# Lifetime of the group-phase channel buffer and the source of the first output-gate blocks at the phase 1 to phase 2 boundary

A Trainium2 kernel in raw Bass, reviewed for correctness before it was run.

## The reference

~~~python
import math
import jax, jax.numpy as jnp
from jax import lax
import numpy as np
D_MODEL = 1024
BATCH = 1
SEQ = 512
DEPTH = 1
NSA_HEADS = 16
NSA_KV_GROUPS = 4
NSA_Q_PER_GROUP = NSA_HEADS // NSA_KV_GROUPS
NSA_HEAD_DIM = 64
CMP_BLOCK = 32
CMP_STRIDE = 16
CMP_HIDDEN = 4 * NSA_HEAD_DIM
SEL_BLOCK = 64
SEL_TOPK = 8
WINDOW = 512
Q_BLOCK = 64
SSM_D_INNER = 2 * D_MODEL
SSM_HEAD_DIM = 64
SSM_HEADS = SSM_D_INNER // SSM_HEAD_DIM
SSM_GROUPS = 4
SSM_STATE = 128
SSM_CONV = 4
SSM_CHUNK = 128
FFN_HIDDEN = 2816
FFN_CONV = 3
Q_W = NSA_HEADS * NSA_HEAD_DIM
KV_W = NSA_KV_GROUPS * NSA_HEAD_DIM
NSA_GATE_W = 3 * NSA_HEADS
SSM_BC_W = SSM_GROUPS * SSM_STATE
SSM_XBC_W = SSM_D_INNER + 2 * SSM_BC_W
IN_SIZES = (Q_W, KV_W, KV_W, KV_W, KV_W, KV_W, KV_W, NSA_GATE_W, SSM_D_INNER, SSM_XBC_W, SSM_HEADS, D_MODEL, D_MODEL)
IN_W = Q_W + 6 * KV_W + NSA_GATE_W + SSM_D_INNER + SSM_XBC_W + SSM_HEADS + 2 * D_MODEL
EPS = 1e-6
NEG_INF = -1e30
kernel_name = 'hybrid_nsa_ssd_convglu_block'
def rms_norm(x, w):
    xf = x.astype(jnp.float32)
    y = xf * lax.rsqrt(jnp.mean(xf * xf, axis=-1, keepdims=True) + EPS)
    return (y * w.astype(jnp.float32)).astype(x.dtype)
def causal_depthwise_conv(x, w, b):
    width = w.shape[0]
    y = lax.conv_general_dilated(x, w[:, None, :].astype(x.dtype), window_strides=(1,),
                                 padding=[(width - 1, 0)], dimension_numbers=('NWC', 'WIO', 'NWC'),
                                 feature_group_count=x.shape[-1])
    return y + b.astype(x.dtype)
def split_columns(u, sizes):
    return jnp.split(u, np.cumsum(sizes)[:-1].tolist(), axis=-1)
def alibi_slopes():
    h = jnp.arange(1, NSA_HEADS + 1, dtype=jnp.float32)
    return jnp.exp2(-8.0 * h / NSA_HEADS).reshape(NSA_KV_GROUPS, NSA_Q_PER_GROUP)
def masked_softmax(s, mask):
    return jax.nn.softmax(jnp.where(mask, s, NEG_INF), axis=-1)
def compress_blocks(kv, tok_idx, pe, w1, w2):
    blk = kv[:, tok_idx] + pe[None, None, :, None, :].astype(kv.dtype)
    b, nc = blk.shape[:2]
    flat = jnp.transpose(blk, (0, 1, 3, 2, 4)).reshape(b, nc, NSA_KV_GROUPS, CMP_BLOCK * NSA_HEAD_DIM)
    return jax.nn.silu(flat @ w1) @ w2
def nsa_mixer(q, k_cmp, v_cmp, k_sel, v_sel, k_win, v_win, g_branch,
              q_gain, k_gain, pe_k, pe_v, wk1, wk2, wv1, wv2):
    b, s = q.shape[:2]
    G, R, dh = NSA_KV_GROUPS, NSA_Q_PER_GROUP, NSA_HEAD_DIM
    f32 = jnp.float32
    q = rms_norm(q.reshape(b, s, G, R, dh), q_gain) * (dh ** -0.5)
    q = jnp.transpose(q, (0, 2, 3, 1, 4))
    def kv_heads(u):
        return u.reshape(b, s, G, dh)
    nc = (s - CMP_BLOCK) // CMP_STRIDE + 1
    cmp_start = jnp.arange(nc) * CMP_STRIDE
    tok_idx = cmp_start[:, None] + jnp.arange(CMP_BLOCK)[None, :]
    cmp_end = cmp_start + CMP_BLOCK - 1
    kc = rms_norm(compress_blocks(kv_heads(k_cmp), tok_idx, pe_k, wk1, wk2), k_gain[0]).transpose(0, 2, 1, 3)
    vc = compress_blocks(kv_heads(v_cmp), tok_idx, pe_v, wv1, wv2).transpose(0, 2, 1, 3)
    nb = s // SEL_BLOCK
    n_sel = min(SEL_TOPK, nb)
    ks = rms_norm(kv_heads(k_sel), k_gain[1]).transpose(0, 2, 1, 3).reshape(b, G, nb, SEL_BLOCK, dh)
    vs = kv_heads(v_sel).transpose(0, 2, 1, 3).reshape(b, G, nb, SEL_BLOCK, dh)
    blk_start = jnp.arange(nb) * SEL_BLOCK
    overlap = ((cmp_start[:, None] <= blk_start[None, :] + SEL_BLOCK - 1)
               & (cmp_end[:, None] >= blk_start[None, :])).astype(f32)
    pad = ((0, 0), (0, 0), (WINDOW, 0), (0, 0))
    kw = jnp.pad(rms_norm(kv_heads(k_win), k_gain[2]).transpose(0, 2, 1, 3), pad)
    vw = jnp.pad(kv_heads(v_win).transpose(0, 2, 1, 3), pad)
    slopes = alibi_slopes()[None, :, :, None, None]
    nqb = s // Q_BLOCK
    q_blocks = jnp.moveaxis(q.reshape(b, G, R, nqb, Q_BLOCK, dh), 3, 0)
    gates = jax.nn.sigmoid(g_branch.astype(f32)).reshape(b, nqb, Q_BLOCK, G, R, 3)
    g_blocks = jnp.transpose(gates, (1, 0, 3, 4, 2, 5))
    bi = jnp.arange(b)[:, None, None, None]
    gi = jnp.arange(G)[None, :, None, None]
    def attend_block(args):
        qb, gb, i = args
        start = i * Q_BLOCK
        t = start + jnp.arange(Q_BLOCK)
        s_c = jnp.einsum('bgrqd,bgcd->bgrqc', qb, kc).astype(f32)
        d_c = t[:, None] - cmp_end[None, :]
        vis_c = d_c >= 0
        p_c = masked_softmax(s_c - slopes * d_c, vis_c) * jnp.any(vis_c, axis=-1, keepdims=True)
        o_c = jnp.einsum('bgrqc,bgcd->bgrqd', p_c.astype(vc.dtype), vc)
        imp = jnp.einsum('bgrqc,cj->bgqj', p_c, overlap)
        cur = t // SEL_BLOCK
        j = jnp.arange(nb)[None, :]
        forced = (j == 0) | (j == cur[:, None]) | (j == cur[:, None] - 1)
        causal_blk = j * SEL_BLOCK <= t[:, None]
        score = jnp.where(forced, jnp.inf, jnp.where(causal_blk, imp, -jnp.inf))
        _, idx = lax.top_k(score, n_sel)
        k_g = ks[bi, gi, idx].reshape(b, G, Q_BLOCK, n_sel * SEL_BLOCK, dh)
        v_g = vs[bi, gi, idx].reshape(b, G, Q_BLOCK, n_sel * SEL_BLOCK, dh)
        pos = (idx[..., None] * SEL_BLOCK + jnp.arange(SEL_BLOCK)).reshape(b, G, Q_BLOCK, n_sel * SEL_BLOCK)
        d_s = (t[:, None] - pos)[:, :, None]
        s_s = jnp.einsum('bgrqd,bgqkd->bgrqk', qb, k_g).astype(f32)
        p_s = masked_softmax(s_s - slopes * d_s, d_s >= 0)
        o_s = jnp.einsum('bgrqk,bgqkd->bgrqd', p_s.astype(v_g.dtype), v_g)
        k_w = lax.dynamic_slice_in_dim(kw, start, Q_BLOCK + WINDOW, axis=2)
        v_w = lax.dynamic_slice_in_dim(vw, start, Q_BLOCK + WINDOW, axis=2)
        pos_w = start - WINDOW + jnp.arange(Q_BLOCK + WINDOW)
        d_w = t[:, None] - pos_w[None, :]
        vis_w = (d_w >= 0) & (d_w < WINDOW) & (pos_w[None, :] >= 0)
        s_w = jnp.einsum('bgrqd,bgkd->bgrqk', qb, k_w).astype(f32)
        p_w = masked_softmax(s_w - slopes * d_w, vis_w)
        o_w = jnp.einsum('bgrqk,bgkd->bgrqd', p_w.astype(v_w.dtype), v_w)
        return gb[..., 0:1] * o_c + gb[..., 1:2] * o_s + gb[..., 2:3] * o_w
    o = lax.map(attend_block, (q_blocks, g_blocks, jnp.arange(nqb)))
    return jnp.transpose(o, (1, 0, 4, 2, 3, 5)).reshape(b, s, NSA_HEADS * dh).astype(v_cmp.dtype)
def segsum(a):
    n = a.shape[-1]
    a_rep = jnp.broadcast_to(a[..., :, None], a.shape + (n,))
    a_rep = jnp.where(jnp.tril(jnp.ones((n, n), bool), -1), a_rep, 0.0)
    seg = jnp.cumsum(a_rep, axis=-2)
    return jnp.where(jnp.tril(jnp.ones((n, n), bool), 0), seg, -jnp.inf)
def ssd_chunked(x, dt, a, bm, cm):
    b, s = x.shape[:2]
    nc, L, G, E = s // SSM_CHUNK, SSM_CHUNK, SSM_GROUPS, SSM_HEADS // SSM_GROUPS
    f32 = jnp.float32
    x = x.reshape(b, nc, L, G, E, SSM_HEAD_DIM).astype(f32)
    dt = dt.reshape(b, nc, L, G, E)
    xdt = x * dt[..., None]
    a_dt = jnp.transpose(dt * a.reshape(G, E), (0, 3, 4, 1, 2))
    bm = bm.reshape(b, nc, L, G, SSM_STATE).astype(f32)
    cm = cm.reshape(b, nc, L, G, SSM_STATE).astype(f32)
    a_cum = jnp.cumsum(a_dt, axis=-1)
    decay_mat = jnp.exp(segsum(a_dt))
    cb = jnp.einsum('bclgn,bcsgn->bgcls', cm, bm)
    y_diag = jnp.einsum('bgecls,bcsgep->bclgep', cb[:, :, None] * decay_mat, xdt)
    decay_states = jnp.exp(a_cum[..., -1:] - a_cum)
    states = jnp.einsum('bclgn,bgecl,bclgep->bcgepn', bm, decay_states, xdt)
    chunk_decay = jnp.exp(a_cum[..., -1])
    def step(h, inp):
        st, dec = inp
        return dec[..., None, None] * h + st, h
    h0 = jnp.zeros((b, G, E, SSM_HEAD_DIM, SSM_STATE), f32)
    _, prev = lax.scan(step, h0, (jnp.moveaxis(states, 1, 0), jnp.moveaxis(chunk_decay, 3, 0)))
    prev = jnp.moveaxis(prev, 0, 1)
    y_off = jnp.einsum('bclgn,bcgepn,bgecl->bclgep', cm, prev, jnp.exp(a_cum))
    return (y_diag + y_off).reshape(b, s, SSM_HEADS, SSM_HEAD_DIM)
def ssd_mixer(z, xbc, dt_raw, conv_w, conv_b, dt_bias, a_log, d_skip, norm_w):
    b, s = z.shape[:2]
    f32 = jnp.float32
    xbc = jax.nn.silu(causal_depthwise_conv(xbc, conv_w, conv_b))
    xs, bm, cm = split_columns(xbc, (SSM_D_INNER, SSM_BC_W, SSM_BC_W))
    xs = xs.reshape(b, s, SSM_HEADS, SSM_HEAD_DIM)
    bm = bm.reshape(b, s, SSM_GROUPS, SSM_STATE)
    cm = cm.reshape(b, s, SSM_GROUPS, SSM_STATE)
    dt = jax.nn.softplus(dt_raw.astype(f32) + dt_bias.astype(f32))
    a = -jnp.exp(a_log.astype(f32))
    y = ssd_chunked(xs, dt, a, bm, cm) + d_skip.astype(f32)[:, None] * xs.astype(f32)
    y = y.reshape(b, s, SSM_D_INNER) * jax.nn.silu(z.astype(f32))
    yg = y.reshape(b, s, SSM_GROUPS, SSM_D_INNER // SSM_GROUPS)
    yg = yg * lax.rsqrt(jnp.mean(yg * yg, axis=-1, keepdims=True) + EPS)
    return (yg.reshape(b, s, SSM_D_INNER) * norm_w.astype(f32)).astype(z.dtype)
def conv_glu_ffn(h, w_up, conv_w, conv_b, w_down):
    u = causal_depthwise_conv(h @ w_up, conv_w, conv_b)
    gate, val = jnp.split(u, 2, axis=-1)
    return (jax.nn.silu(gate) * val) @ w_down
def setup_inputs(seed: int = 0) -> dict:
    key = jax.random.key(seed)
    k = jax.random.split(key, 32)
    f32 = jnp.float32
    L = DEPTH
    dh = NSA_HEAD_DIM
    def nrm(kk, shape, scale):
        return jax.random.normal(kk, shape, f32) * scale
    dt0 = jnp.exp(jax.random.uniform(k[14], (L, SSM_HEADS), f32, math.log(1e-3), math.log(1e-1)))
    return {
        'x': nrm(k[0], (BATCH, SEQ, D_MODEL), 1.0),
        'norm1_w': 1.0 + nrm(k[1], (L, D_MODEL), 0.02),
        'w_in': nrm(k[2], (L, D_MODEL, IN_W), D_MODEL ** -0.5),
        'nsa_q_gain': 1.0 + nrm(k[3], (L, dh), 0.02),
        'nsa_k_gain': 1.0 + nrm(k[4], (L, 3, dh), 0.02),
        'cmp_pe_k': nrm(k[5], (L, CMP_BLOCK, dh), 0.02),
        'cmp_pe_v': nrm(k[6], (L, CMP_BLOCK, dh), 0.02),
        'cmp_wk1': nrm(k[7], (L, CMP_BLOCK * dh, CMP_HIDDEN), (CMP_BLOCK * dh) ** -0.5),
        'cmp_wk2': nrm(k[8], (L, CMP_HIDDEN, dh), CMP_HIDDEN ** -0.5),
        'cmp_wv1': nrm(k[9], (L, CMP_BLOCK * dh, CMP_HIDDEN), (CMP_BLOCK * dh) ** -0.5),
        'cmp_wv2': nrm(k[10], (L, CMP_HIDDEN, dh), CMP_HIDDEN ** -0.5),
        'ssm_conv_w': nrm(k[11], (L, SSM_CONV, SSM_XBC_W), SSM_CONV ** -0.5),
        'ssm_conv_b': nrm(k[12], (L, SSM_XBC_W), 0.01),
        'ssm_dt_bias': dt0 + jnp.log(-jnp.expm1(-dt0)),
        'ssm_a_log': jnp.log(jax.random.uniform(k[13], (L, SSM_HEADS), f32, 1.0, 16.0)),
        'ssm_d': 1.0 + nrm(k[15], (L, SSM_HEADS), 0.01),
        'ssm_norm_w': 1.0 + nrm(k[16], (L, SSM_D_INNER), 0.02),
        'w_proj_a': nrm(k[17], (L, Q_W, D_MODEL), Q_W ** -0.5),
        'w_proj_b': nrm(k[18], (L, SSM_D_INNER, D_MODEL), SSM_D_INNER ** -0.5),
        'w_out': nrm(k[19], (L, D_MODEL, D_MODEL), D_MODEL ** -0.5),
        'norm2_w': 1.0 + nrm(k[20], (L, D_MODEL), 0.02),
        'ffn_w_up': nrm(k[21], (L, D_MODEL, 2 * FFN_HIDDEN), D_MODEL ** -0.5),
        'ffn_conv_w': nrm(k[22], (L, FFN_CONV, 2 * FFN_HIDDEN), FFN_CONV ** -0.5),
        'ffn_conv_b': nrm(k[23], (L, 2 * FFN_HIDDEN), 0.01),
        'ffn_w_down': nrm(k[24], (L, FFN_HIDDEN, D_MODEL), FFN_HIDDEN ** -0.5),
    }
def reference(x, norm1_w, w_in, nsa_q_gain, nsa_k_gain, cmp_pe_k, cmp_pe_v, cmp_wk1, cmp_wk2,
              cmp_wv1, cmp_wv2, ssm_conv_w, ssm_conv_b, ssm_dt_bias, ssm_a_log, ssm_d, ssm_norm_w,
              w_proj_a, w_proj_b, w_out, norm2_w, ffn_w_up, ffn_conv_w, ffn_conv_b, ffn_w_down):
    for layer in range(DEPTH):
        h = rms_norm(x, norm1_w[layer])
        (q, k_c, v_c, k_s, v_s, k_w, v_w, g_nsa, z, xbc, dt_raw,
         gate_a, gate_b) = split_columns(h @ w_in[layer], IN_SIZES)
        y_a = nsa_mixer(q, k_c, v_c, k_s, v_s, k_w, v_w, g_nsa, nsa_q_gain[layer], nsa_k_gain[layer],
                        cmp_pe_k[layer], cmp_pe_v[layer], cmp_wk1[layer], cmp_wk2[layer],
                        cmp_wv1[layer], cmp_wv2[layer])
        y_b = ssd_mixer(z, xbc, dt_raw, ssm_conv_w[layer], ssm_conv_b[layer], ssm_dt_bias[layer],
                        ssm_a_log[layer], ssm_d[layer], ssm_norm_w[layer])
        merged = jax.nn.sigmoid(gate_a) * (y_a @ w_proj_a[layer]) + jax.nn.sigmoid(gate_b) * (y_b @ w_proj_b[layer])
        x = x + merged @ w_out[layer]
        x = x + conv_glu_ffn(rms_norm(x, norm2_w[layer]), ffn_w_up[layer], ffn_conv_w[layer],
                             ffn_conv_b[layer], ffn_w_down[layer])
    return x
_drawn_inputs = setup_inputs
def setup_inputs(seed=0):
    import zlib
    import numpy as np
    out = dict(_drawn_inputs(seed))
    spreads = {}
    factors = {'norm1_w': 3.089,
     'nsa_q_gain': 8.0,
     'nsa_k_gain': 8.0,
     'cmp_pe_k': 8.0,
     'cmp_pe_v': 31.114,
     'ssm_conv_b': 7.769,
     'ssm_d': 64.0,
     'ssm_norm_w': 5.524,
     'norm2_w': 4.363,
     'ffn_conv_b': 8.0}
    for name, (base, spread) in spreads.items():
        noise = np.random.default_rng([zlib.crc32(name.encode()), seed]).standard_normal(out[name].shape)
        drawn = base * np.exp(spread * noise) if base else spread * noise
        out[name] = __import__('jax').numpy.asarray(drawn.astype(out[name].dtype))
    for name, factor in factors.items():
        out[name] = (out[name] * factor).astype(out[name].dtype)
    return out
~~~

## The kernel before

This version read memory that it had not written, or went out of bounds:

~~~text
RuntimeError: Attempt to read data for sbuf tensor sg (id: 104) accessed memory that's potentially conflicting with
  - chan (line 69, 
~~~

Parts that the change does not touch are left out, as marked.

~~~python
from contextlib import ExitStack
import concourse.bass as bass
from concourse import mybir
F32 = mybir.dt.float32
F32R = mybir.dt.float32r
I32 = mybir.dt.int32
ALU = mybir.AluOpType
ACT = mybir.ActivationFunctionType
AX = mybir.AxisListType
ds = bass.ds
P = 128
T = 512
NT = T // P
D = 1024
KD = D // P
G = 4
R = 4
DH = 64
NH = G * R
NC = (T - 32) // 16 + 1
SH = 32
SE = SH // G
SD = 2048
F = 2816
FB = F // P
EPS = 1e-6
NEG = -1e30
C_Q, C_KC, C_VC, C_KS, C_VS, C_KW, C_VW = 0, 1024, 1280, 1536, 1792, 2048, 2304
C_GATE, C_Z, C_X = 2560, 2608, 4656
C_B, C_C = C_X + SD, C_X + SD + 512
C_DT, C_GA, C_GB = 7728, 7760, 8784
CW, CB_, QG, KG = 0, 96, 120, 121
FW01, PEK, PEV = 0, 88, 104
FW2, FBI, N1, N2, SN = 0, 44, 88, 96, 104
PRE_BLOCKS = 9
GROUP_BLOCKS = 14
GATE_BLOCKS = 2 * KD
U_GRP = B_GRP = PRE_BLOCKS
U_GAT = B_GAT = PRE_BLOCKS + G * GROUP_BLOCKS
U_MRG = B_MRG = U_GAT + GATE_BLOCKS - 4
U_OUT, B_OUT = U_MRG + 3 * KD, B_MRG + 2 * KD
U_UP, B_UP = U_OUT + KD, B_OUT + KD
U_DN, B_DN = U_UP + 2 * FB, B_UP + 2 * FB
UNITS = U_DN + 3 * KD
BX, BB, BC, BZ, BF = 0, 4, 5, 6, 10
ACT_GRP = 2
DVE_GRP = 141
class Count:
    def __init__(self, eng, sem):
        self.eng, self.sem, self.base, self.k, self.i, self.per = eng, sem, 0, 0, None, 0
    def value(self):
        return self.base + self.k if self.i is None else self.i * self.per + (self.base + self.k)
    def done(self, ins):
        ins.then_inc(self.sem, 1)
        self.k += 1
    def fence(self):
        self.eng.wait_ge(self.sem, self.value())
    def loop(self, i, per):
        self.base, self.k, self.i, self.per = self.base + self.k, 0, i, per
    def end(self, trips):
        assert self.k == self.per, (self.k, self.per)
        self.base, self.k, self.i = self.base + trips * self.per, 0, None
def wait_alone(eng, sem, value, passed):
    eng.wait_ge(sem, value)
    eng.sem_inc(passed, 1)
def program(nc, io, out, spill):
    with ExitStack() as ctx:
        def sb(name, shape, dt=F32, c=ctx):
            return c.enter_context(nc.sbuf_tensor(name, shape, dt))
        def bank(name):
            return ctx.enter_context(nc.psum_tensor(name, [P, 512], F32))
        def sem(name):
            return ctx.enter_context(nc.semaphore(name))
        wraw = [sb(f"wraw{s}", [P, 8, P]) for s in range(2)]
        whi = [sb(f"whi{s}", [P, 8, P], F32R) for s in range(2)]
        wlo = [sb(f"wlo{s}", [P, 8, P], F32R) for s in range(2)]
        ident = sb("ident", [P, P])
        pcol = sb("pcol", [P, 3, P])
        stat = sb("stat", [P, NT])
        rstd = sb("rstd", [P, 32])
        newton = [sb(f"newton{i}", [P, 32]) for i in range(4)]
        hstage = [sb(f"hstage{i}", [P, T]) for i in range(2)]
        ph12 = ExitStack()
        hT = [sb("hT_hi", [P, KD, T], F32R, ph12), sb("hT_lo", [P, KD, T], F32R, ph12)]
        ph1 = ExitStack()
        chan = sb("chan", [P, 4, T], c=ph1)
        tri_le = sb("tri_le", [P, P], c=ph1)
        gt = sb("strict_gt", [P, P], c=ph1)
        ones = sb("ones", [P, P], c=ph1)
        negdist = sb("negdist", [P, T], c=ph1)
        cmask = sb("cmask", [P, T], c=ph1)
        negdist_c = sb("negdist_c", [P, NT, NC], c=ph1)
        cmask_c = sb("cmask_c", [P, NT, NC], c=ph1)
        anyvis = sb("anyvis", [P, NT], c=ph1)
        slopes = sb("slopes", [P, NH], c=ph1)
        gates = sb("gates", [P, NT, 48], c=ph1)
        dt_all = sb("dt_all", [P, NT, SH], c=ph1)
        adt = sb("adt", [P, NT, SH], c=ph1)
        dec = sb("dec", [P, 3, NT, SH], c=ph1)
        drow = sb("drow", [P, 3, SH], c=ph1)
        kcT = sb("kcT", [P, G, 32], c=ph1)
        vc_all = sb("vc_all", [NC, G, DH], c=ph1)
        pre = ExitStack()
        xt = sb("xt", [P, NT, D], c=pre)
        prow = sb("prow", [P, 3, P], c=pre)
        small = sb("small", [P, T], c=pre)
        spt = [sb(f"spt{i}", [P, NT, SH], c=pre) for i in range(6)]
        sqj = sb("sqj", [P, D], c=pre)
        cst = [sb(f"cst{i}", [P, G, T], c=pre) for i in range(2)]
        cw1 = [sb(f"cw1_{i}", [P, 16, 256], c=pre) for i in range(2)]
        cw2 = [sb(f"cw2_{i}", [P, 2, DH], c=pre) for i in range(2)]
        pebias = sb("pebias", [P, 4], c=pre)
        hid = sb("hid", [P, 4, G * NC], c=pre)
        kv_c = sb("kv_c", [NC, 2, G, DH], c=pre)
        sq_c = sb("sq_c", [NC, G, DH], c=pre)
        kdup = sb("kdup", [NC, G, 2, DH], c=pre)
        pre.close()
        tok = sb("tok", [P, 4, NT, P], c=ph1)
        sq = sb("sq", [P, NT, P], c=ph1)
        ss = sb("ss", [P, 4, 8], c=ph1)
        tokn = [sb(f"tokn{i}", [P, NT, P], c=ph1) for i in range(2)]
        qT = [sb(f"qT{i}", [P, T], c=ph1) for i in range(2)]
        kT = [sb(f"kT{i}", [P, T], c=ph1) for i in range(2)]
        kcg = sb("kcg", [P, NC], c=ph1)
        vcg = sb("vcg", [P, R, DH], c=ph1)
        hbias = [sb(f"hbias{i}", [P, T], c=ph1) for i in range(2)]
        cbias = sb("cbias", [P, NT, R, NC], c=ph1)
        cs = sb("cs", [P, NT, R, 32], c=ph1)
        cstat = sb("cstat", [P, 3, NT * R], c=ph1)
        WID = 1280
        off = {3: 0, 2: 512, 1: 896, 0: 1152}
        negmx = [sb(f"negmx{i}", [P, NT], c=ph1) for i in range(2)]
        rsum = [sb(f"rsum{i}", [P, NT], c=ph1) for i in range(2)]
        pscale = [sb(f"pscale{i}", [P, NT], c=ph1) for i in range(2)]
        pT = sb("pT", [P, WID], c=ph1)
        offT = [0, 512, 896, 1152]
        ycopy = sb("ycopy", [P, T], c=ph1)
        ysp = [[sb(f"y{h}{i}", [P, T], F32R, ph1) for h in ("hi", "lo")] for i in range(2)]
        xraw = [sb(f"xraw{i}", [P, T], c=ph1) for i in range(2)]
        xc = sb("xc", [P, 6, T], c=ph1)
        zchan = sb("zchan", [P, 4, T], c=ph1)
        amask = [sb(f"amask{i}", [P, 4, P], c=ph1) for i in range(2)]
        Ldec = [sb(f"Ldec{i}", [P, 4, P], c=ph1) for i in range(2)]
        state = sb("state", [P, 3, T], c=ph1)
        stc = sb("stc", [P, 2, T], c=ph1)
        yoff = sb("yoff", [P, 3, T], c=ph1)
        piece_a = sb("piece_a", [P, 2 * WID], c=ph1)
        piece_b = sb("piece_b", [P, 2 * WID], c=ph1)
        piece_c = sb("piece_c", [P, R * T], c=ph1)
        sneg = [piece_a[:, WID * i:WID * (i + 1)] for i in range(2)]
        prob = [piece_b[:, WID * i:WID * (i + 1)] for i in range(2)]
        pcT = piece_c[:, 0:T]
        xdt = piece_a[:, 0:NT * T].rearrange("p (c t) -> p c t", c=NT)
        xdt2 = piece_b[:, 0:3 * T].rearrange("p (c t) -> p c t", c=3)
        Bt = piece_b[:, 3 * T:4 * T].rearrange("p (c n) -> p c n", c=NT)
        CBm = piece_b[:, 4 * T:5 * T].rearrange("p (c n) -> p c n", c=NT)
        zs = piece_c[:, :].rearrange("p (c t) -> p c t", c=NT)
        Xt = tok[:, :, :, :].rearrange("p c a n -> p c (a n)")
        ph1.close()
        ph2 = ExitStack()
        sg = sb("sg", [P, GATE_BLOCKS, T], c=ph2)
        yT = [sb("yT_hi", [P, 24, T], F32R, ph2), sb("yT_lo", [P, 24, T], F32R, ph2)]
        mT = hT
        pj = sb("pj", [P, 2, T], c=ph2)
        ph2.close()
        ph12.close()
        ph3 = ExitStack()
        h2T = [sb("h2T_hi", [P, KD, T], F32R, ph3), sb("h2T_lo", [P, KD, T], F32R, ph3)]
        x1 = sb("x1", [P, NT, D], c=ph3)
        xres = sb("xres", [P, NT, D], c=ph3)
        ochan = [sb(f"ochan{i}", [P, T], c=ph3) for i in range(2)]
        otok = [sb(f"otok{i}", [P, NT, P], c=ph3) for i in range(2)]
        otile = [sb(f"otile{i}", [P, NT, P], c=ph3) for i in range(2)]
        u_rw = sb("u_raw", [P, 2 * T], c=ph3)
        u_raw = [u_rw[:, T * i:T * (i + 1)] for i in range(2)]
        u_c = [sb(f"u_c{i}", [P, T], c=ph3) for i in range(2)]
        u_a = sb("u_a", [P, T], c=ph3)
        aT = [sb("aT_hi", [P, FB, T], F32R, ph3), sb("aT_lo", [P, FB, T], F32R, ph3)]
        ph3.close()
        gb = [bank("g0"), bank("g1")]
        tb = [bank("t0"), bank("t1")]
        s0, s1, s2, ob = bank("s0"), bank("s1"), bank("s2"), bank("ob")
        w_loaded = [sem("w_loaded0"), sem("w_loaded1")]
        w_hi, w_lo, mm_done, g_rel = sem("w_hi"), sem("w_lo"), sem("mm_done"), sem("g_rel")
        x_loaded, p_loaded, c_loaded = sem("x_loaded"), sem("p_loaded"), sem("c_loaded")
        sp_passed, dve_passed = sem("sp_passed"), sem("dve_passed")
        const_ready, prow_zero = sem("const_ready"), sem("prow_zero")
        t_fill, t_rel = sem("t_fill"), sem("t_rel")
        act_seq, dve_seq, pool_seq = sem("act_seq"), sem("dve_seq"), sem("pool_seq")
        pcol_ready, sumsq, xn_ready, h_hi, h_lo = (sem(n) for n in (
            "pcol_ready", "sumsq", "xn_ready", "h_hi", "h_lo"))
        sp_in, sp_exp, sp_u, sp_ln, ea_log, adt_ready = (sem(n) for n in (
            "sp_in", "sp_exp", "sp_u", "sp_ln", "ea_log", "adt_ready"))
        dec_ready, hid_ready, kc_ready, gates_ready = (sem(n) for n in (
            "dec_ready", "hid_ready", "kc_ready", "gates_ready"))
        tokn_ready, gcopy_ready = sem("tokn_ready"), sem("gcopy_ready")
        s_fill, s_rel, c_sub, c_exp, pc_ready = (sem(n) for n in (
            "s_fill", "s_rel", "c_sub", "c_exp", "pc_ready"))
        p_exp, p_ready, pv_done = sem("p_exp"), sem("p_ready"), sem("pv_done")
        y_hi, y_lo = sem("y_hi"), sem("y_lo")
        st_done = [sem("st_done0"), sem("st_done1")]
        conv_done, xc_ready = sem("conv_done"), sem("xc_ready")
        am_ready, seg_fill, seg_exp, m_ready, ymm = (sem(n) for n in (
            "am_ready", "seg_fill", "seg_exp", "m_ready", "ymm"))
        xdt_ready, state_ready, yz_ready, ysq_done, yn_rstd, yn_ready = (sem(n) for n in (
            "xdt_ready", "state_ready", "yz_ready", "ysq_done", "yn_rstd", "yn_ready"))
        bar = [sem("phase1_over"), sem("phase2_over"), sem("pre_over")]
        ya_loaded, yb_loaded, xr_loaded = sem("ya_loaded"), sem("yb_loaded"), sem("xr_loaded")
        mrg_ready, m_hi, m_lo = sem("mrg_ready"), sem("m_hi"), sem("m_lo")
        x1_ready, o_ready = sem("x1_ready"), sem("o_ready")
        out_done = [sem("out_done0"), sem("out_done1")]
        silu_u, u_conv, a_ready, a_hi, a_lo = (sem(n) for n in (
            "silu_u", "u_conv", "a_ready", "a_hi", "a_lo"))
        TP, TG = 15, 62
        T_OUT = TP + TG * G
        T_H2 = T_OUT + KD
        T_DN = T_H2 + KD
        K_TOK, K_BACK, K_CMP, K_UNIT, K_XZ, K_BT, K_ST, K_YO, K_Y = 0, 4, 8, 10, 42, 50, 52, 55, 58
        block = ctx.enter_context(nc.Block())
        def w_in_cols(c, n=P):
            return io["w_in"][0, :, c:c + n] if isinstance(c, int) else io["w_in"][0, :, ds(c, n)]
        @block.sync
        def _(sp):
            def load(u, slot, parts):
                if not isinstance(u, int) or u >= 2:
                    if isinstance(u, int):
                        sp.wait_ge(w_lo, u - 1)
                    else:
                        wait_alone(sp, w_lo, u - 1, sp_passed)
                for dst, src in parts:
                    sp.dma_start(dst, src).then_inc(w_loaded[slot], 16)
# ... lines 232 to 352 left out
        CONSTS = 9
        @block.tensor
        def _(pe):
# ... lines 356 to 439 left out
            with pe.Fori(0, G) as g:
# ... lines 441 to 445 left out
                for b in range(4):
                    tau, par = T_(K_TOK + b)
                    pe.wait_ge(g_rel, g * GROUP_BLOCKS + (B_GRP - 4 + b + 1))
                    transposes(tau, par, [(tb[par][:, P * i:P * (i + 1)], chan[:, b, P * i:P * (i + 1)])
                                          for i in range(NT)])
                grp_gemm(BX)
# ... lines 452 to 612 left out
        def _(act):
# ... lines 614 to 685 left out
            seq.done(nc.scalar.activation(gates[:, :, :], tb[1][:, :].rearrange("p (i n) -> p i n", i=NT)[:, :, 0:48],
                                          ACT.Sigmoid))
            nc.scalar.activation(spt[0][:, :, :], tb[1][:, :].rearrange("p (i n) -> p i n", i=NT)[:, :, 48:80],
                                 ACT.Copy).then_inc(t_rel, 1)
# ... lines 690 to 694 left out
            def first_chan(b):
                hi(5 + b + 2, (5 + b) % 2)
                nc.scalar.activation(chan[:, b, :], gb[(5 + b) % 2][:, :], ACT.Copy).then_inc(g_rel, 1)
            act.wait_ge(sp_in, 1)
            nc.scalar.activation(spt[1][:, :, :], spt[1][:, :, :], ACT.Exp).then_inc(sp_exp, 1)
# ... lines 700 to 715 left out
            nc.scalar.activation(dec[:, :, :, :].rearrange("p q i h -> p (q i h)"), tb[1][:, 0:384], ACT.Exp).then_inc(t_rel, 1)
            first_chan(3)
            t_wait(14)
            nc.scalar.activation(kcT[:, :, 0:NC], tb[0][:, 0:P].rearrange("p (g c) -> p g c", g=G)[:, :, 0:NC], ACT.Copy,
                                 scale=pcol[:, 0, KG:KG + 1]).then_inc(t_rel, 1)
            act.drain().then_inc(bar[2], 1)
            act.wait_ge(bar[2], 3)
            for i in range(2):
                act.sem_inc(st_done[i], 32)
            with act.Fori(0, G) as g:
                seq.loop(g, ACT_GRP)
                def T_(k):
                    return g * TG + (TP + k), (TP + k) % 2
                def took(b):
                    u = g * GROUP_BLOCKS + (U_GRP + b)
                    hi(u + 2, (U_GRP + b) % 2)
                    return gb[(B_GRP + b) % 2]
                def evac_tok(b):
                    tau, par = T_(K_TOK + b)
                    t_wait(tau)
                    nc.scalar.activation(tok[:, b, :, :].rearrange("p i n -> p (i n)"), tb[par][:, :], ACT.Copy).then_inc(t_rel, 1)
                def evac_chan(b):
                    src = took(BF + b)
                    nc.scalar.activation(chan[:, b, :], src[:, :], ACT.Copy).then_inc(g_rel, 1)
                def evac_x(b):
                    src = took(b)
                    q = b - BX
                    if q >= 2:
                        act.wait_ge(conv_done, g * 6 + (q - 1))
                    nc.scalar.activation(xraw[q % 2][:, :], src[:, :], ACT.Copy).then_inc(g_rel, 1)
                def evac_z(b):
                    src = took(b)
                    nc.scalar.activation(zchan[:, b - BZ, :], src[:, :], ACT.Copy).then_inc(g_rel, 1)
                for b in range(4):
                    evac_tok(b)
                evac_x(BX)
                evac_x(BX + 1)
                for b, (dst, gain) in enumerate(((qT[0], QG), (qT[1], QG), (kT[0], KG + 1), (kT[1], KG + 2))):
                    tau, par = T_(K_BACK + b)
                    t_wait(tau)
                    nc.scalar.activation(dst[:, :], tb[par][:, :], ACT.Copy, scale=pcol[:, 0, gain:gain + 1]).then_inc(t_rel, 1)
                act.wait_ge(c_sub, g + 1)
                cs3 = cs[:, :, :, :].rearrange("p i r c -> p (i r) c")[:, :, 0:NC]
                nc.scalar.activation(cs3, cs3, ACT.Exp).then_inc(c_exp, 1)
                def o_copy(pair):
                    act.wait_ge(pv_done, g * 8 + (4 * pair + 4))
                    spill_hi(pair, pair, lambda: nc.scalar.activation(ycopy[:, :], ob[:, :], ACT.Copy))
                def spill_hi(e, buf, make):
                    seq.done(make())
                    act.wait_ge(st_done[buf], g * 96 + 32 * (e // 2 + 1))
                    seq.fence()
                    nc.scalar.activation(ysp[buf][0][:, :], ycopy[:, :], ACT.Copy).then_inc(y_hi, 1)
                def spill_out(e, buf, kt):
                    act.wait_ge(y_lo, g * 6 + (e + 1))
                    for q in range(2):
                        act.dma_start(spill[q, ds(kt, 1)].rearrange("a p t -> p (a t)"), ysp[buf][q][:, :].bitcast(F32)).then_inc(st_done[buf], 16)
                for n in range(8):
                    for i in (3, 2, 1, 0):
                        act.wait_ge(s_rel, g * 27 + (2 + 3 * n + {3: 0, 2: 1, 1: 2, 0: 2}[i] + 1))
                        o, w = off[i], P * (i + 1)
                        nc.scalar.activation(prob[n % 2][:, o:o + w], sneg[n % 2][:, o:o + w], ACT.Exp, scale=-1.0,
                                             bias=negmx[n % 2][:, i:i + 1],
                                             accum_out=rsum[n % 2][:, i:i + 1]).then_inc(p_exp, 1)
                    if n == 4:
                        o_copy(0)
                    if n == 5:
                        spill_out(0, 0, g * 2)
                    b = BX + 2 + n
                    (evac_x if b < BZ else evac_z)(b)
                    if n == 0:
                        for q in range(2):
                            tau, par = T_(K_CMP + q)
                            t_wait(tau)
                            nc.scalar.activation(pcT[:, 256 * q:256 * (q + 1)], tb[par][:, 0:256], ACT.Copy).then_inc(t_rel, 1)
                    for j in range(NT):
                        tau, par = T_(K_UNIT + 4 * n + j)
                        w = P * (NT - j)
                        t_wait(tau)
                        if n > 0 and j == 0:
                            act.wait_ge(pv_done, g * 8 + n)
                        nc.scalar.activation(pT[:, offT[j]:offT[j] + w], tb[par][:, 0:w], ACT.Copy).then_inc(t_rel, 1)
                act.wait_ge(conv_done, g * 6 + 6)
                nc.scalar.activation(xc[:, :, :], xc[:, :, :], ACT.Silu).then_inc(xc_ready, 1)
                o_copy(1)
                evac_chan(0)
                for c in range(NT):
                    tau, par = T_(K_XZ + 2 * c)
                    t_wait(tau)
                    nc.scalar.activation(Xt[:, c, :], tb[par][:, :], ACT.Copy).then_inc(t_rel, 1)
                    t_wait(tau + 1)
                    nc.scalar.activation(zs[:, c, :], tb[1 - par][:, :], ACT.Silu).then_inc(t_rel, 1)
                spill_out(1, 1, g * 2 + 1)
                for q in range(2):
                    tau, par = T_(K_BT + q)
                    t_wait(tau)
                    nc.scalar.activation(Bt[:, 2 * q:2 * q + 2, :].rearrange("p c n -> p (c n)"), tb[par][:, 0:256],
                                         ACT.Copy).then_inc(t_rel, 1)
                def seg_e(k):
                    act.wait_ge(seg_fill, g * 8 + (k + 1))
                    if k >= 2:
                        act.wait_ge(ymm, g * 8 + (k - 1))
                    nc.scalar.activation(Ldec[k % 2][:, :, :].rearrange("p h n -> p (h n)"), (s1, s2)[k % 2][:, :],
                                         ACT.Exp).then_inc(seg_exp, 1)
                seg_e(0)
                seg_e(1)
                for c in range(3):
                    tau, par = T_(K_ST + c)
                    t_wait(tau)
                    dst = state[:, 0, :] if c == 0 else stc[:, c - 1, :]
                    nc.scalar.activation(dst, tb[par][:, :], ACT.Copy).then_inc(t_rel, 1)
                evac_chan(1)
                for k in range(8):
                    if k < 6:
                        seg_e(k + 2)
                    if k % 2 == 1 and k < 7:
                        tau, par = T_(K_YO + k // 2)
                        t_wait(tau)
                        nc.scalar.activation(yoff[:, k // 2, :], tb[par][:, :], ACT.Copy).then_inc(t_rel, 1)
                    if k >= 3 and k % 2 == 1:
                        c = (k - 3) // 2
                        act.wait_ge(yz_ready, g * 4 + (c + 1))
                        nc.scalar.activation(ycopy[:, :], zs[:, c, :], ACT.Square, accum_out=stat[:, c:c + 1]).then_inc(ysq_done, 1)
                        act.wait_ge(ysq_done, g * 4 + (c + 1))
                act.wait_ge(yz_ready, g * 4 + 4)
                nc.scalar.activation(ycopy[:, :], zs[:, 3, :], ACT.Square, accum_out=stat[:, 3:4]).then_inc(ysq_done, 1)
                evac_chan(2)
                act.wait_ge(yn_rstd, g + 1)
                for c in range(NT):
                    nc.scalar.activation(zs[:, c, :], zs[:, c, :], ACT.Copy, scale=rstd[:, c:c + 1]).then_inc(yn_ready, 1)
                evac_chan(3)
                act.wait_ge(ysq_done, g * 4 + 4)
                for b in range(4):
                    tau, par = T_(K_Y + b)
                    t_wait(tau)
                    nc.scalar.activation(ycopy[:, :], tb[par][:, :], ACT.Copy,
                                         scale=pcol[:, 2, ds(g * 4 + (SN + b), 1)]).then_inc(t_rel, 1)
                    e = 2 + b
                    act.wait_ge(st_done[b % 2], g * 96 + 32 * (e // 2 + 1))
                    act.wait_ge(t_rel, tau + 1)
                    nc.scalar.activation(ysp[b % 2][0][:, :], ycopy[:, :], ACT.Copy).then_inc(y_hi, 1)
                    spill_out(e, b % 2, g * 4 + (8 + b))
            seq.end(G)
            act.drain().then_inc(bar[0], 1)
            act.wait_ge(bar[0], 3)
            act.wait_ge(g_rel, B_GAT)
            nc.scalar.activation(sg[:, 0:4, :], sg[:, 0:4, :], ACT.Sigmoid).then_inc(gates_ready, 1)
            for s in range(4, GATE_BLOCKS):
                u = U_GAT - 4 + s
                hi(u + 2, u % 2)
                nc.scalar.activation(sg[:, s, :], gb[u % 2][:, :], ACT.Sigmoid).then_inc(g_rel, 1)
            with act.Fori(0, KD // 2) as m2:
                for j in range(2):
                    m = m2 * 2 + j
                    def took(q):
                        hi(m2 * 6 + (U_MRG + 3 * j + q + 2), (U_MRG + 3 * j + q) % 2)
                    took(0)
                    act.wait_ge(mrg_ready, m * 2 + 2)
                    nc.scalar.activation(pj[:, 0, :], gb[B_MRG % 2][:, :], ACT.Copy).then_inc(g_rel, 1)
                    took(1)
                    took(2)
                    nc.scalar.activation(pj[:, 1, :], gb[(B_MRG + 1) % 2][:, :], ACT.Copy).then_inc(g_rel, 1)
                    act.wait_ge(mrg_ready, m * 2 + 4)
                    nc.scalar.activation(mT[0][:, ds(m, 1), :].rearrange("p a t -> p (a t)"), hstage[j][:, :],
                                         ACT.Copy).then_inc(m_hi, 1)
            act.drain().then_inc(bar[1], 1)
            act.wait_ge(bar[1], 3)
            with act.Fori(0, KD // 2) as m2:
                for j in range(2):
                    hi(m2 * 2 + (U_OUT + j + 2), (U_OUT + j) % 2)
                    nc.scalar.activation(ochan[j][:, :], gb[(B_OUT + j) % 2][:, :], ACT.Copy).then_inc(g_rel, 1)
                for j in range(2):
                    tau, par = m2 * 2 + (T_OUT + j), (T_OUT + j) % 2
                    t_wait(tau)
                    act.wait_ge(x1_ready, m2 * 2 + (j + 1))
                    nc.scalar.activation(otok[j][:, :, :].rearrange("p i n -> p (i n)"), tb[par][:, :], ACT.Copy).then_inc(t_rel, 1)
            act.wait_ge(x1_ready, KD + 2)
            for i in range(NT):
                if i:
                    seq.fence()
                ins = nc.scalar.activation(u_rw[:, :], x1[:, i, :], ACT.Square, accum_out=stat[:, i:i + 1])
                if i < NT - 1:
                    seq.done(ins)
            ins.then_inc(sumsq, 1)
            split_h(1, T_H2, N2, h2T)
            with act.Fori(0, FB) as j:
                for q in range(2):
                    hi(j * 2 + (U_UP + q + 2), (U_UP + q) % 2)
                    act.wait_ge(u_conv, j * 2 + (q + 1))
                    nc.scalar.activation(u_raw[q][:, :], gb[(B_UP + q) % 2][:, :], ACT.Copy).then_inc(g_rel, 1)
                act.wait_ge(u_conv, j * 2 + 4)
                nc.scalar.activation(u_c[0][:, :], u_c[0][:, :], ACT.Silu).then_inc(silu_u, 1)
                act.wait_ge(a_ready, j + 1)
                nc.scalar.activation(aT[0][:, ds(j, 1), :].rearrange("p a t -> p (a t)"), u_a[:, :], ACT.Copy).then_inc(a_hi, 1)
            def down(m2, final):
                for j in range(2):
                    for q in range(3):
                        if not (final and 3 * j + q >= 4):
                            hi(m2 * 6 + (U_DN + 3 * j + q + 2), (U_DN + 3 * j + q) % 2)
                    act.wait_ge(mm_done, m2 * 6 + (U_DN + 3 * j + 3))
                    nc.scalar.activation(ochan[j][:, :], gb[(B_DN + j) % 2][:, :], ACT.Copy).then_inc(g_rel, 1)
                    tau, par = m2 * 2 + (T_DN + j), (T_DN + j) % 2
                    t_wait(tau)
                    act.wait_ge(o_ready, m2 * 2 + (j + 1))
                    nc.scalar.activation(otok[j][:, :, :].rearrange("p i n -> p (i n)"), tb[par][:, :], ACT.Copy).then_inc(t_rel, 1)
                    act.wait_ge(o_ready, m2 * 2 + (j + 3))
                    m = m2 * 2 + j
                    dst = out[0].rearrange("(i p) d -> p i d", p=P)
                    dst = dst[:, :, m * P:(m + 1) * P] if isinstance(m, int) else dst[:, :, ds(m * P, P)]
                    act.dma_start(dst, otile[j][:, :, :]).then_inc(out_done[j], 16)
            with act.Fori(0, KD // 2 - 1) as m2:
                down(m2, False)
            down(KD // 2 - 1, True)
            for j in range(2):
                act.wait_ge(out_done[j], 16 * (KD // 2 + 1))
        @block.vector
        def _(dve):
            seq = Count(dve, dve_seq)
            V = nc.vector
            def rsqrt(dst, src, n, scale, last=None):
                rows_ = src.shape[0]
                v, y, a = (newton[i][0:rows_, 0:n] for i in range(3))
                seq.done(V.tensor_scalar(v, src, scale, EPS, ALU.mult, ALU.add))
                seq.fence()
                seq.done(V.tensor_scalar(a.bitcast(I32), v.bitcast(I32), 1, None, ALU.logical_shift_right))
                seq.fence()
                seq.done(V.tensor_scalar(y.bitcast(I32), a.bitcast(I32), -1, 0x5F3759DF, ALU.mult, ALU.add))
                for it in range(4):
                    seq.fence()
                    seq.done(V.scalar_tensor_tensor(a, y, -0.5, y, ALU.mult, ALU.mult))
                    seq.fence()
                    seq.done(V.tensor_tensor(a, a, v, ALU.mult))
                    seq.fence()
                    out_ = dst if it == 3 else y
                    ins_ = V.scalar_tensor_tensor(out_, a, 1.5, y, ALU.add, ALU.mult)
                    if it == 3 and last is not None:
                        ins_.then_inc(last, 1)
                    else:
                        seq.done(ins_)
                if last is None:
                    seq.fence()
            def lo_h(rnd, dst):
                for k in range(KD):
                    dve.wait_ge(h_hi, rnd * KD + k + 1)
                    V.tensor_tensor(dst[1][:, k, :], hstage[k % 2][:, :], dst[0][:, k, :].bitcast(F32),
                                    ALU.subtract).then_inc(h_lo, 1)
            def normalise(src, dst):
                for i in range(NT):
                    seq.done(V.tensor_scalar(dst[:, i, :], src[:, i, :], rstd[:, i:i + 1], None, ALU.mult))
                seq.fence()
            V.memset(prow[:, :, :], 0.0).then_inc(prow_zero, 1)
            for h in range(NH):
                seq.done(V.memset(slopes[:, h:h + 1], 2.0 ** (-8.0 * (h + 1) / NH)))
            dve.wait_ge(sumsq, 1)
            rsqrt(rstd[:, 0:NT], stat[:, :], NT, 1.0 / D)
            for i in range(NT):
                ins = V.tensor_scalar(xt[:, i, :], xt[:, i, :], rstd[:, i:i + 1], None, ALU.mult)
                if i < NT - 1:
                    seq.done(ins)
            ins.then_inc(xn_ready, 1)
            dve.wait_ge(t_rel, 1)
            seq.done(V.tensor_scalar(pcol[:, 0, QG:QG + 1], pcol[:, 0, QG:QG + 1], DH ** -0.5, None, ALU.mult))
            lo_h(0, hT)
            dve.wait_ge(t_rel, 10)
            dve.wait_ge(ea_log, 1)
            raw, e, u, lnu, w, al = spt
            seq.done(V.tensor_tensor(raw[:, :, :], raw[:, :, :],
                                     drow[:, 0, :].unsqueeze(1).broadcast_to((P, NT, SH)), ALU.add))
            seq.fence()
            V.scalar_tensor_tensor(e[:, :, :], raw[:, :, :], -1.0, raw[:, :, :], ALU.mult, ALU.min).then_inc(sp_in, 1)
            dve.wait_ge(sp_exp, 1)
            V.tensor_scalar(u[:, :, :], e[:, :, :], 1.0, None, ALU.add).then_inc(sp_u, 1)
            dve.wait_ge(sp_u, 1)
            seq.done(V.scalar_tensor_tensor(w[:, :, :], u[:, :, :], -1.0, e[:, :, :], ALU.add, ALU.subtract))
            seq.done(V.reciprocal(dt_all[:, :, :], u[:, :, :]))
            seq.fence()
            seq.done(V.scalar_tensor_tensor(w[:, :, :], w[:, :, :], -1.0, dt_all[:, :, :], ALU.mult, ALU.mult))
            dve.wait_ge(sp_ln, 1)
            seq.fence()
            seq.done(V.tensor_tensor(w[:, :, :], w[:, :, :], lnu[:, :, :], ALU.add))
            seq.fence()
            seq.done(V.scalar_tensor_tensor(dt_all[:, :, :], raw[:, :, :], 0.0, w[:, :, :], ALU.max, ALU.add))
            seq.fence()
            V.scalar_tensor_tensor(adt[:, :, :], dt_all[:, :, :], -1.0,
                                   al[:, 0, :].unsqueeze(1).broadcast_to((P, NT, SH)), ALU.mult, ALU.mult).then_inc(adt_ready, 1)
            dve.wait_ge(t_rel, 13)
            seq.done(V.tensor_tensor(sq_c[:, :, :], kv_c[:, 0, :, :], kv_c[:, 0, :, :], ALU.mult))
            seq.done(V.tensor_copy(vc_all[:, :, :], kv_c[:, 1, :, :]))
            seq.fence()
            seq.done(V.tensor_reduce(stat[0:NC, :], sq_c[:, :, :], AX.X, ALU.add))
            seq.fence()
            rsqrt(rstd[0:NC, 0:G], stat[0:NC, :], G, 1.0 / DH)
# ... lines 1007 to 1213 left out
            dve.sem_inc(mrg_ready, 2)
            dve.wait_ge(gates_ready, 1)
            with dve.Fori(0, KD // 2) as m2:
                seq.loop(m2, 2)
                for j in range(2):
# ... lines 1219 to 1221 left out
                    dve.wait_ge(g_rel, m2 * 4 + (B_MRG + 2 * j + 1))
                    V.tensor_tensor(pj[:, 0, :], pj[:, 0, :], one(sg, m), ALU.mult).then_inc(mrg_ready, 1)
                    dve.wait_ge(g_rel, m2 * 4 + (B_MRG + 2 * j + 2))
                    seq.done(V.tensor_tensor(pj[:, 1, :], pj[:, 1, :], one(sg, m + KD), ALU.mult))
                    seq.fence()
                    dve.wait_ge(mrg_ready, m * 2 + 3)
# ... lines 1228 to 1281 left out
_INS = ['x', 'norm1_w', 'w_in', 'nsa_q_gain', 'nsa_k_gain', 'cmp_pe_k', 'cmp_pe_v', 'cmp_wk1', 'cmp_wk2', 'cmp_wv1',
        'cmp_wv2', 'ssm_conv_w', 'ssm_conv_b', 'ssm_dt_bias', 'ssm_a_log', 'ssm_d', 'ssm_norm_w', 'w_proj_a',
        'w_proj_b', 'w_out', 'norm2_w', 'ffn_w_up', 'ffn_conv_w', 'ffn_conv_b', 'ffn_w_down']
def kernel(**inputs):
# ... lines 1286 to 1290 left out
    for name in _INS:
        a = np.ascontiguousarray(inputs[name])
        arrays[f"in_{name}"] = a
        io[name] = nc.dram_tensor(f"in_{name}", a.shape, mybir.dt.from_np(a.dtype), kind="ExternalInput").ap()
    out = nc.dram_tensor("out", (1, T, D), F32, kind="ExternalOutput").ap()
    spill = nc.dram_tensor("spill", (2, 24, P, T), F32, kind="Internal").ap()
# ... lines 1297 to 1300 left out
~~~

## The change

The last trip of the group loop uses its four look-ahead GEMM blocks for the first four gate blocks, and ScalarE evacuates them into `chan`. The change moves `chan` into the scope shared by phases 1 and 2 (`c=ph12`), so it outlives the phase 1 buffers. The opening sigmoid of phase 2 then reads `chan` by name and writes `sg[:, 0:4, :]`, instead of working in place through an address shared by two tensors. The other twelve gate blocks still go from PSUM straight into `sg`.

~~~diff
--- before.py
+++ after.py
@@ -81,10 +81,10 @@
         newton = [sb(f"newton{i}", [P, 32]) for i in range(4)]
         hstage = [sb(f"hstage{i}", [P, T]) for i in range(2)]
         ph12 = ExitStack()
         hT = [sb("hT_hi", [P, KD, T], F32R, ph12), sb("hT_lo", [P, KD, T], F32R, ph12)]
+        chan = sb("chan", [P, 4, T], c=ph12)
         ph1 = ExitStack()
-        chan = sb("chan", [P, 4, T], c=ph1)
         tri_le = sb("tri_le", [P, P], c=ph1)
         gt = sb("strict_gt", [P, P], c=ph1)
         ones = sb("ones", [P, P], c=ph1)
         negdist = sb("negdist", [P, T], c=ph1)
@@ -857,9 +857,9 @@
             seq.end(G)
             act.drain().then_inc(bar[0], 1)
             act.wait_ge(bar[0], 3)
             act.wait_ge(g_rel, B_GAT)
-            nc.scalar.activation(sg[:, 0:4, :], sg[:, 0:4, :], ACT.Sigmoid).then_inc(gates_ready, 1)
+            nc.scalar.activation(sg[:, 0:4, :], chan[:, :, :], ACT.Sigmoid).then_inc(gates_ready, 1)
             for s in range(4, GATE_BLOCKS):
                 u = U_GAT - 4 + s
                 hi(u + 2, u % 2)
                 nc.scalar.activation(sg[:, s, :], gb[u % 2][:, :], ACT.Sigmoid).then_inc(g_rel, 1)
~~~

## The check

The check is the build for the chip, then a run in the instruction-level simulator with its race detector on. The run must end, and the outputs must be finite and agree with the reference within bounds. The ways it can end:

A. it passes
B. a data race: two accesses to the same memory (SBUF, PSUM or DRAM) that nothing orders, a PSUM bank conflict among them
C. a semaphore race: a wait that different increments can meet, or an increment or clear that is not ordered with a wait and can change what the wait sees
D. deadlock or hang: instructions wait on each other for ever, whether the build finds the cycle, the simulator stops, or the run times out
E. NaN or inf turns up in an output or on the way
F. wrong values: finite, but they differ from the reference by more than the check allows
G. a read of memory that was never written or still holds another tile's data, or an access out of bounds
H. the build refuses the kernel: no space, an operand or instruction that the hardware rules do not allow, or a check of the builder such as low-precision accumulation
I. the chip stops the program with an error

## The review, before the run

**Ownership of the bytes.** Previously `chan` was the first tensor of `ph1` and `sg` the first of `ph2`, both directly after `hT`. The sigmoid therefore read `chan`'s bytes under the name `sg`, and the simulator refused it. Now `chan` is entered into `ph12` after `hT` and stays live until `ph12.close()`. The read uses the tensor that was written, and no phase 1 or phase 2 tensor can overlap it.

**Writer to reader.** ScalarE writes all four blocks in `evac_chan(0..3)`, each with `.then_inc(g_rel, 1)`. Each trip gives 6 `evac_x`, 4 `evac_z` and 4 `evac_chan`, which is 14. With 9 pre-blocks, `g_rel` is 9 + 4·14 = 65 = `B_GAT`, and `act.wait_ge(g_rel, B_GAT)` stands directly before the sigmoid. The same-engine read after write is covered. PE reads `chan` only at the head of each trip, so PE does not read it after the last trip, and no later `evac_chan` rewrites it.

**Sigmoid to merge.** The sigmoid increments `gates_ready` and VectorE waits for 1. Blocks 4 to 15 add 12 to `g_rel`, giving 77 = `B_MRG`. VectorE waits for `B_MRG + 2*j + 1` or more before using `one(sg, m)`, so all twelve are complete.

**Shapes.** Source and destination are both [128, 4, 512] F32. Blocks 0 to 3 of gate_a match `sg` index m for m below 4.

**Space, in bytes per partition.**
- The base tensors take about 31,376; `hT` takes 32,768 and `chan` 8,192.
- Phase 2 adds `sg` 32,768, `yT` 98,304 and `pj` 4,096. The total is about 207,504.
- Phase 1 keeps its addresses and tops out near 209,700. Phase 3 is near 209,550.
- Both already built, and the Trainium skill, "SBUF — State Buffer", puts the usable space near 208 KiB (212,992). Phase 2 is not the peak.
- The scopes still close in stack order.

**Shifted phase 2 buffers.** `sg`, `yT` and `pj` move up by 8 KiB.
- `sg` now covers `tri_le`, `gt`, `ones`, `negdist` and their neighbours. ScalarE writes it only after `act.wait_ge(bar[0], 3)`.
- `pj` now lies over `piece_c`. It is first written by ScalarE after the same barrier.
- `ysp` is about 123,676 to 131,868 and is the source of the last spill DMAs. It falls inside the SSM part of `yT_hi` (121,488 to 154,256). Loading that part requires the spill to have completed, so it should wait on `st_done`; those SP lines are not shown.
- The attention part of `yT_hi` (105,104 to 121,488) ends before `ysp`.

**Phase 3 reuse.** `x1` (from 64,144) overlaps the retired `chan`. ScalarE's read of `chan` precedes its `bar[1]` drain. `xres` overlapped `sg` before the change and still does, so it needs the same barrier as before.

**Numbering.** Gate units 65 to 76 use bank `u % 2`. The last `evac_chan` prepares weight unit 42 + 9 + 13 + 2 = 66 and the first gate block prepares 67, so the sequence is unbroken. `U_MRG` is 77 with bank 1 first, matching `gb[B_MRG % 2]`. In the last `down`, skipping from 4 onward stops at unit 176 = `UNITS - 1`.

**`pj` reuse.** The seed of 2 on `mrg_ready` meets the first wait, and two increments per m meet `m * 2 + 4`. The wait at the next m protects both halves of `pj`.

**Numerics.** It is the same sigmoid on the same fp32 values, so the change introduces no new rounding.

**Least trusted place.** Two hidden parts matter. One is the weight loading for the look-ahead blocks of trip g = 3, which must fetch gate columns from 7760. The other is the rest of phases 2 and 3, which the earlier failure kept from being proved. The visible counts there agree, and no other cross-tensor read is visible: `mT = hT` and `u_raw` are views of one tensor.

Chances: A 0.70, B 0.07, C 0.03, D 0.03, E 0.02, F 0.08, G 0.05, H 0.01, I 0.01.

Forecast: A

## The result

The version passed the check.

## Why

The earlier run decides the main point. It stopped on a read of `sbuf tensor sg` that conflicted with `chan`. That fits the old sigmoid, which read `sg[:, 0:4, :]` although only `chan` had been written there. The changed version passes, and the diff touches only the scope of `chan` and the source of that sigmoid.

**Ownership.** `chan` is now entered with `c=ph12` after `hT` and before `ph1`. It occupies 64,144 to 72,336 bytes per partition, and `sg` starts at 72,336. These figures assume no padding between tensors. `ph1` and `ph2` both close before `ph12`, so the bytes keep one owner through both phases. Moving `chan` while leaving the sigmoid on `sg` would have read bytes that `tri_le`, `gt` and their neighbours held in phase 1 (not run).

**Producer to consumer.** `evac_chan(0..3)` writes `chan`, each with `.then_inc(g_rel, 1)`. Nine early blocks and four trips of 14 give 9 + 56 = 65 = `B_GAT`, and `act.wait_ge(g_rel, B_GAT)` stands before the read. A larger value could have hung, because ScalarE itself makes the following visible increments, after this wait. A smaller one would have weakened this wait, but the drain counted by `act.wait_ge(bar[0], 3)` also lies between writes and read.

**Reuse of `chan` inside the loop.** PE reads block b after waiting for `g * GROUP_BLOCKS + (B_GRP - 4 + b + 1)`. At g = 1 that is 20 + b, exactly the increment of `evac_chan(b)` in trip 0. ScalarE overwrites `chan` only after `evac_tok` has waited for the transposes of that trip. After trip 3 no visible line writes `chan` again, so it holds the four look-ahead blocks.

**Block sequence.** The last `evac_chan` is unit 64 and prepares unit 66. The first gate block taken from PSUM is unit 65, in bank 1, and prepares 67. Twelve such blocks bring `g_rel` to 77 = `B_MRG`, which VectorE's merge waits exceed. Starting that loop at s = 0 would have asked for four increments of `g_rel` more than the later waits allow for (not run).

**Moved neighbours.** `sg`, `yT` and `pj` rise by 8,192 bytes. The visible writes to `sg` and `pj` follow `act.wait_ge(bar[0], 3)`. In phase 3, `ochan` and `otok` (96,912 to 105,104) now lie over the top of `sg`. ScalarE writes both only after `act.wait_ge(bar[1], 3)`.

**Space.** Phase 2 ends near 207,504 bytes, below phase 1 at about 209,692, which had already built at the same addresses.

**Not settled.** The loads into `yT`, `xres` and the gate weights lie in lines left out. The pass shows that they held in this run, not which waits order them. No run shows whether reading `chan` by name with `chan` still in `ph1` would also have passed.

## On a chip

A pass shows the ordering and values of the simulated program, and no run on a chip is shown. ScalarE's sigmoid there is a table fit with an error budget (the Trainium skill, "ScalarE: Activation LUTs"); whether the simulator reproduces that error is not shown.

## The review in hindsight

The forecast was right. The deciding step was to treat the fault as one of ownership: "The read uses the tensor that was written, and no phase 1 or phase 2 tensor can overlap it." The review then counted `g_rel` to 65 and checked what the 8 KiB shift put on top of what.

There is one real gap, and one count that the printed lines do not show. Under phase 3 reuse it names `x1` over `chan` and says that `xres` still overlaps `sg`, but it misses the overlaps that the shift created: `ochan` and `otok` now sit on `sg`, where they sat on `yT_hi` before. ScalarE writes them after `act.wait_ge(bar[1], 3)`, a visible line; the other two increments of `bar[1]` lie in lines left out, and the run passed.

It also states "two increments per m" for `mrg_ready` as though counted. Only one increment inside that loop is visible, on the multiply into `pj[:, 0, :]`; the other follows only from the waits on `m * 2 + 3` and `m * 2 + 4`.

Its doubts about the `yT` and gate-weight loads concerned lines left out, and it marked them as not shown.

## What to carry to other kernels

When data must survive a change of phase, keep it in a tensor whose scope spans both phases and read it under the name that wrote it; here the simulator refused the read through a second tensor at the same address. After widening a scope, recompute the address of every later tensor and list the new overlaps in each following phase, then find the barrier for each. Recheck the largest phase total against the usable space, and carry the block counter across the boundary with real numbers.
